# A change to a kernel

A Trainium2 kernel in raw Bass. Each change is traced through the code before it is run; then its result is given, and at the end why.

## The inputs

From the reference program:

~~~python
D_MODEL = 1024
BATCH = 1
SEQ = 256
DEPTH = 2
HEAD_DIM = 64
A_HEADS = 8
A_KV = 2
B_HEADS = 8
B_KV = 2
C_HEADS = 16
D_FF = 2816
GRID_W = 64
Q_BLOCK = 128
WINDOW = 128
NA_KH = 8
NA_KW = 16
ROPE_THETA = 10000.0
EPS = 1e-6
EVEN_IN = (A_HEADS + 2 * A_KV + B_HEADS + 2 * B_KV) * HEAD_DIM
EVEN_OUT = (A_HEADS + B_HEADS) * HEAD_DIM
ODD_IN = 3 * C_HEADS * HEAD_DIM
ODD_OUT = C_HEADS * HEAD_DIM
NEG_INF = -1e30
DEPTH_2 = 1
N_ATTN_HEADS = 8
ATTN_HEAD_DIM = 64
ATTN_WIDTH = N_ATTN_HEADS * ATTN_HEAD_DIM
N_REC_HEADS = 4
REC_HEAD_DIM = 128
REC_WIDTH = N_REC_HEADS * REC_HEAD_DIM
D_MIX = ATTN_WIDTH + REC_WIDTH
IN_COLS = 3 * ATTN_WIDTH + N_ATTN_HEADS + 4 * REC_WIDTH
CONV_WIDTH = 3
FOX_BLOCK = 128
HGRN_CHUNK = 64
LN_EPS = 1e-5
RMS_EPS = 1e-6
DEEPNORM_ALPHA = (2.0 * DEPTH_2) ** 0.25
DEEPNORM_BETA = (8.0 * DEPTH_2) ** -0.25
_drawn_inputs = setup_inputs
def setup_inputs(seed=0):
    out = dict(first_inputs(seed))
    for name, value in second_inputs(seed + 1).items():
        if name != "x":
            out[name + "_2"] = value
    return out
def setup_inputs(seed=0):
    import zlib
    import numpy as np
    out = dict(_drawn_inputs(seed))
    spreads = {}
    factors = {'a_q_norm': 6.509,
     'a_k_norm': 7.196,
     'b_sink': 8.0,
     'c_rel_bias': 3.087,
     'fox_f_bias_2': 4.666,
     'fox_norm_g_2': 3.433,
     'hgrn_norm_g_2': 6.089,
     'ln_mix_b_2': 2.846,
     'conv_b_2': 8.0,
     'ln_ffn_b_2': 2.737}
    for name, (base, spread) in spreads.items():
        noise = np.random.default_rng([zlib.crc32(name.encode()), seed]).standard_normal(out[name].shape)
        drawn = base * np.exp(spread * noise) if base else spread * noise
        out[name] = __import__('jax').numpy.asarray(drawn.astype(out[name].dtype))
    for name, factor in factors.items():
        out[name] = (out[name] * factor).astype(out[name].dtype)
    return out
~~~

## The kernel

This version passes the check below. Parts that the changes do not touch are left out, as marked.

~~~python
from contextlib import ExitStack
import numpy as np
import concourse.bass as bass
from concourse import mybir
F32 = mybir.dt.float32
F32R = mybir.dt.float32r
I32 = mybir.dt.int32
U32 = mybir.dt.uint32
ACT = mybir.ActivationFunctionType
ALU = mybir.AluOpType
AX_X = mybir.AxisListType.X
P = 128
S = 256
TB = S // P
DM = 1024
KC = DM // P
FF = 2816
UNIT = 2048
RING = 3
# ... lines 20 to 25 left out
HD = 64
SCALE = HD ** -0.5
GRID_W = 64
NA_KW = 16
# ... lines 30 to 34 left out
C_IDENT = 0
# ... lines 36 to 42 left out
def constant_table():
# ... lines 44 to 66 left out
    first = np.clip(c - NA_KW // 2, 0, GRID_W - NA_KW)
# ... lines 68 to 76 left out
        for part in range(2):
# ... lines 78 to 82 left out
def build(nc, io, out):
    ctx = ExitStack()
    with ctx:
# ... lines 86 to 91 left out
        def sem(name):
            return ctx.enter_context(nc.semaphore(name))
        raw = [sb(f"raw{n}", [P, UNIT]) for n in range(RING)]
        w_hi = [sb(f"w_hi{n}", [P, UNIT], F32R) for n in range(RING)]
        w_lo = [sb(f"w_lo{n}", [P, UNIT], F32R) for n in range(RING)]
        X = sb("x_tok", [P, TB, DM])
# ... lines 98 to 129 left out
        PS = ctx.enter_context(nc.psum_tensor("ps", [P, 8, 512], F32))
        ident = consts[:, C_IDENT:C_IDENT + P]
# ... lines 132 to 203 left out
        w_landed = [sem(f"w_landed{n}") for n in range(RING)]
        w_hi_ready = sem("w_hi_ready")
        w_lo_ready = sem("w_lo_ready")
# ... lines 207 to 222 left out
        def split_hi(act, n, i=0):
# ... lines 224 to 226 left out
            act.wait_ge(w_landed[slot], 16 * i + 16 * loads(n))
            if n >= RING:
                act.wait_ge(w_released, 3 * i + (n - RING + 1))
            act.activation(w_hi[slot][:, :], raw[slot][:, :], ACT.Copy).then_inc(w_hi_ready, 1)
        def split_lo(dve, n, i=0):
            if isinstance(i, int) and n + 3 * i >= TOTAL_UNITS:
                return
            slot = n % RING
            dve.wait_ge(w_hi_ready, 3 * i + (n + 1))
            dve.tensor_tensor(w_lo[slot][:, :], raw[slot][:, :], w_hi[slot][:, :].bitcast(F32),
                              ALU.subtract).then_inc(w_lo_ready, 1)
# ... lines 238 to 261 stand in the diff
                sp.wait_ge(w_lo_ready, 3 * i + (n - RING + 1))
            sp.dma_start(view(raw[slot]), src).then_inc(w_landed[slot], 16)
        def feat_view(w):
            return w[:, :].rearrange("p (k n) -> p k n", k=KC)
# ... lines 266 to 273 left out
        def load_ranges(sp, n, w, half, cols):
            slot = n % RING
            sp.wait_ge(w_lo_ready, n - RING + 1)
            for a, col in enumerate(cols):
                sp.dma_start(tok_view(raw[slot])[:, :, 256 * a:256 * a + 256],
                             w[half * 512:(half + 1) * 512, col:col + 256].rearrange("(k p) n -> p k n", p=P))\
                  .then_inc(w_landed[slot], 16)
        def down_src(w, row):
            return w[bass.ds(row, 256), :].rearrange("(k p) n -> p k n", p=P)
        def three(mm, o, ahi, alo, bhi, blo, first, last):
            mm(o, ahi, bhi, start=first, stop=False)
# ... lines 285 to 287 left out
        def feat_unit(pe, n, bank, i=0, ready=None, between=None, parts=(0, 1)):
            slot = n % RING
            if 0 in parts:
                pe.wait_ge(w_lo_ready, 3 * i + (n + 1))
            for t in parts:
                if between is not None and t == 1:
                    between(pe)
                for k in range(KC):
                    if ready is not None and t == 0:
                        ready(pe, k)
                    a, b = feat_view(w_hi[slot]), feat_view(w_lo[slot])
# ... lines 299 to 303 left out
        def feat_unit_first(pe, n, bank, norm):
# ... lines 305 to 307 left out
            else:
                pe.wait_ge(w_lo_ready, n + 1)
            a, b = feat_view(w_hi[slot]), feat_view(w_lo[slot])
            for half in range(2):
                if n == 0 and half == 1:
                    pe.wait_ge(w_lo_ready, 1)
# ... lines 314 to 337 left out
        def wide_unit(pe, n, bank, i=0, between=None):
            slot = n % RING
            pe.wait_ge(w_hi_ready, 3 * i + (n + 1))
# ... lines 341 to 344 left out
            pe.wait_ge(w_lo_ready, 3 * i + (n + 1))
# ... lines 346 to 348 left out
        def wide_unit_first(pe, n, norm):
            slot = n % RING
            pe.wait_ge(w_lo_ready, n + 1)
# ... lines 352 to 362 left out
        def wide_unit_start(pe, norm):
            for half in range(2):
                ks = range(4 * half, 4 * half + 4)
                pe.wait_ge((start_hi, w_hi_ready)[half], 1)
# ... lines 367 to 370 left out
                pe.wait_ge((start_lo, w_lo_ready)[half], 1)
# ... lines 372 to 374 left out
        def wide_unit_halves(pe, n, norm):
            slot = n % RING
            pe.wait_ge(w_lo_ready, n + 1)
# ... lines 378 to 396 left out
        def feat_unit_halves(pe, n, bank, norm):
            slot = n % RING
            pe.wait_ge(w_lo_ready, n + 1)
# ... lines 400 to 421 left out
        def weight_fill(pe, n, count):
            slot = n % RING
            pe.wait_ge(w_lo_ready, n + 1)
            for _ in range(count):
                pe.matmul(PS[:, 3, :], w_hi[slot][:, 0:P], w_hi[slot][:, 0:512], start=True, stop=True)
        def tok_unit(pe, n, half, banks, ready=None, done=None, between=None, parts=(0, 1), src=None, off=0,
# ... lines 428 to 430 left out
            if 0 in parts:
                pe.wait_ge(w_lo_ready, n + 1)
# ... lines 433 to 447 left out
        def tok_quarters(pe, n, banks, ready, src, pos, phase, order, done):
            slot = n % RING
            hi, lo = src
            if 0 in pos:
                pe.wait_ge(w_lo_ready, n + 1)
# ... lines 453 to 464 left out
        def down_unit(pe, n, first, last_unit, i=0, between=None):
            hi, lo = (gu_last_hi, gu_last_lo) if last_unit else (gu_hi, gu_lo)
            slot = n % RING
            pe.wait_ge(w_lo_ready, 3 * i + (n + 1))
# ... lines 469 to 502 left out
        class LateNorm:
# ... lines 504 to 514 left out
            def x_wait(self, eng, q):
                if self.at:
                    eng.wait_ge(self.x_ready, 4 * self.at - 4 + q + 1)
                else:
                    eng.wait_ge(x_in[QUARTERS[q][1]], 16)
# ... lines 520 to 523 left out
            def pe_turn(self, pe, q):
                tb, half = QUARTERS[q]
                self.x_wait(pe, q)
                if self.banks[q] in self.banks[:q]:
                    pe.wait_ge(self.lo, 16 * self.at + 4 * self.banks.index(self.banks[q]) + 4)
                for k in range(4):
                    kk = 4 * half + k
                    m = pe.transpose(self.sums(q, k), X[:, tb, kk * P:(kk + 1) * P], ident)
                m.then_inc(self.turned, 1)
            def ready(self, pe, k):
                pe.wait_ge(self.lo, 16 * self.at + (5 + k if k < 4 else 9 + k))
            def act_square(self, act, q):
                tb, half = QUARTERS[q]
                self.x_wait(act, q)
                f = slice(half * 512, (half + 1) * 512)
                act.activation(XN[:, tb, f], X[:, tb, f], ACT.Square, scale=1.0 / 32.0,
                               accum_out=ss[:, 2 * half + tb:2 * half + tb + 1]).then_inc(self.square, 1)
            def act_hi(self, act, q):
                tb, half = QUARTERS[q]
                act.wait_ge(self.turned, 4 * self.at + q + 1)
                for k in range(4):
                    kk = 4 * half + k
                    m = act.activation(h_hi[:, kk, tb * P:(tb + 1) * P], self.sums(q, k), ACT.Copy,
                                       scale=self.gain_col(kk))
                m.then_inc(self.hi, 1)
# ... lines 549 to 554 left out
            def dve_lo(self, dve, q):
                tb, half = QUARTERS[q]
                dve.wait_ge(self.hi, 4 * self.at + q + 1)
                for k in range(4):
                    kk = 4 * half + k
                    at = slice(tb * P, (tb + 1) * P)
                    dve.scalar_tensor_tensor(h_lo[:, kk, at], self.sums(q, k), self.gain_col(kk),
                                             h_hi[:, kk, at].bitcast(F32), ALU.mult, ALU.subtract).then_inc(self.lo, 1)
# ... lines 563 to 577 left out
            def pe_wide(self, pe):
                self.wait_rs(pe)
                for tb in range(TB):
                    m = pe.transpose(PS[:, self.wide_bank, tb * P:(tb + 1) * P], rs_tok[:, tb:tb + 1].to_broadcast([P, P]), ident)
                m.then_inc(self.wide_turned, 1)
            def act_wide(self, act):
                act.wait_ge(self.wide_turned, self.wides)
                act.activation(rs_wide[:, :], PS[:, self.wide_bank, 0:S], ACT.Copy).then_inc(self.wide_ready, 1)
# ... lines 586 to 589 left out
        class Norm:
# ... lines 591 to 598 left out
            def pe_turn(self, pe, q):
                tb, half = QUARTERS[q]
                pe.wait_ge(self.normed, self.at * 4 + q + 1)
                for k in range(4):
                    kk = 4 * half + k
                    m = pe.transpose(PS[:, self.banks[q], k * P:(k + 1) * P], self.src[:, tb, kk * P:(kk + 1) * P], ident)
                m.then_inc(self.turned, 1)
# ... lines 606 to 634 left out
        class Ffn:
# ... lines 636 to 645 left out
            def __init__(self, at, name, wg, wu, wd, norm, after, conv=False):
                self.u0, self.b = first_unit[name], at * FF_STEPS
                self.wg, self.wu, self.wd, self.norm, self.conv = wg, wu, wd, norm, conv
                self.after, self.banks_before = after, 3 * at
                if conv:
# ... lines 651 to 654 left out
            def sp(self, sp):
                u = self.u0
                if u:
                    load_unit(sp, u, feat_src(self.wg, 0), feat_view)
                load_unit(sp, u + 1, feat_src(self.wu, 0), feat_view)
                load_unit(sp, u + 2, feat_src(self.wg, 256), feat_view)
                load_unit(sp, u + 3, feat_src(self.wu, 256), feat_view)
                load_unit(sp, u + 4, down_src(self.wd, 0), down_view)
                with sp.Fori(0, FF_STEPS - 2) as i:
                    load_unit(sp, u + 5, feat_src(self.wg, i * 256 + 512), feat_view, i)
                    load_unit(sp, u + 6, feat_src(self.wu, i * 256 + 512), feat_view, i)
                    load_unit(sp, u + 7, down_src(self.wd, i * 256 + 256), down_view, i)
                load_unit(sp, u + 3 * FF_STEPS - 1, down_src(self.wd, FF - 256), down_view)
            def pe(self, pe, following=None):
                u = self.u0
                if self.conv:
                    wide_unit_halves(pe, u, self.norm)
                    self.up(pe, u + 1, 1, 0, None)
                else:
                    if u == 0:
# ... lines 675 to 681 stand in the diff
                down_unit(pe, u + 4, True, False)
                with pe.Fori(0, FF_STEPS - 2) as i:
                    self.up(pe, u + 5, 0, i, i + 2)
                    self.up(pe, u + 6, 1, i, i + 2)
# ... lines 686 to 688 left out
                def turns(pe, q):
                    if q:
                        following.pe_turn(pe, q - 1)
                down_unit(pe, u + 3 * FF_STEPS - 1, False, True, between=None if following is None else turns)
                if following is not None:
                    following.pe_turn(pe, 2)
            def up(self, pe, n, which, i, free, between=None):
                if free is not None:
                    pe.wait_ge(self.gate_added if which == 0 else self.up_added, free + self.b)
                wide_unit(pe, n, 2 * which, i, between=between)
            def act_second_halves(self, act, which, at):
                act.wait_ge(w_released, self.u0 + 1 + which + at)
                o = (conv_u[:, which] if self.conv else (ffn_act, ffn_up)[which]).rearrange("p (t s) -> p t s", t=2)
                act.activation(o, PS[:, 2 * which:2 * which + 2, S:2 * S], ACT.Copy)                   .then_inc((self.gate_second, self.up_second)[which], 1)
            def add_halves(self, dve, which, i):
                dve.wait_ge((self.gate_second, self.up_second)[which], i + (self.b + 1))
                o = (conv_u[:, which] if self.conv else (ffn_act, ffn_up)[which]).rearrange("p (t s) -> p t s", t=2)
                dve.tensor_tensor(o, PS[:, 2 * which:2 * which + 2, 0:S], o, ALU.add)                   .then_inc((self.gate_added, self.up_added)[which], 1)
# ... lines 707 to 729 left out
                m.then_inc(self.a_conv if which == 0 else self.u_conv, 1)
            def act_step(self, act, i, first):
                u, r = self.u0, (0 if first else i - 1)
# ... lines 733 to 745 stand in the diff
                self.act_second_halves(act, 1, at_u)
                if self.conv:
                    self.conv_tap2(act, 1, i)
# ... lines 749 to 755 left out
                if not first and split_first:
                    split_hi(act, u + 6, i=r)
                act.wait_ge(self.gu_done, i + (self.b + 1))
                if not first and not last:
                    act.wait_ge(w_released, u + 3 * r + 5)
                hi = gu_last_hi if last else gu_hi[:, :, :]
                act.activation(hi, ffn_gu.rearrange("p (t s) -> p t s", t=2), ACT.Copy)\
# ... lines 763 to 765 left out
            def act(self, act):
                self.act_step(act, 0, True)
                self.act_step(act, 1, False)
                with act.Fori(1, FF_STEPS - 2) as i:
                    self.act_step(act, i + 1, False)
                self.act_step(act, FF_STEPS - 1, False)
# ... lines 772 to 779 stand in the diff
                    if first:
                        self.norm.wait_wide(dve)
                    dve.wait_ge(self.gate_added, i + (self.b + 1))
                    gate = ffn_act.rearrange("p (t s) -> p t s", t=2)
                    self.norm.scale(dve, gate, gate).then_inc(self.gate_scaled, 1)
                split_lo(dve, u + 3 if first else u + 5, i=r)
                self.add_halves(dve, 1, i)
                if self.conv:
# ... lines 788 to 790 left out
                    if not first:
                        dve.wait_ge(self.gulo_done, i + self.b)
                    dve.tensor_tensor(ffn_gu, ffn_act, ffn_up, ALU.mult).then_inc(self.gu_done, 1)
                else:
                    dve.wait_ge(self.up_added, i + (self.b + 1))
                    dve.wait_ge(self.act_done, i + (self.b + 1))
                    if not first:
# ... lines 798 to 801 left out
                if not first and split_first:
                    split_lo(dve, u + 6, i=r)
                dve.wait_ge(self.guhi_done, i + (self.b + 1))
                hi, lo = (gu_last_hi, gu_last_lo) if last else (gu_hi[:, :, :], gu_lo[:, :, :])
                dve.tensor_tensor(lo, ffn_gu.rearrange("p (t s) -> p t s", t=2), hi.bitcast(F32), ALU.subtract)\
                   .then_inc(self.gulo_done, 1)
                if not split_first:
                    split_lo(dve, u + 6, i=r)
            def dve(self, dve, then=None, following=None):
                self.dve_step(dve, 0, True)
                if not self.conv:
# ... lines 813 to 816 left out
                if not self.conv:
# ... lines 818 to 834 left out
        class OutProj:
# ... lines 836 to 839 left out
            def sp(self, sp):
                for j in range(4):
                    rows = j // 2 if self.passes is None else self.passes[j // 2][0]
# ... lines 843 to 885 left out
        class Proj:
# ... lines 887 to 926 left out
            def pe(self, pe, n, parts=(0, 1)):
# ... lines 928 to 940 left out
                elif isinstance(chunk, Proj.Feat):
                    feat_unit(pe, self.u0 + n, chunk.bank, ready=ready, parts=parts,
                              between=self.norm.pe_wide if self.feat_first and n == 1 else None)
                else:
                    tok_unit(pe, self.u0 + n, j, (chunk.bank, chunk.bank + 1), ready=ready, parts=parts,
                             between=turn if self.late and n == 0 else second_bank if j == 0 and second_free else None)
# ... lines 947 to 950 left out
            def act(self, act, n, split=True):
# ... lines 952 to 959 left out
                if self.late and isinstance(chunk, Proj.Feat):
                    act.wait_ge(self.dve_out, c + 1)
                    act.activation(chunk.out, chunk.scaled, ACT.Copy).then_inc(self.act_out, 1)
# ... lines 963 to 969 left out
                elif chunk.lo is not None:
                    act.activation(chunk.out, src, ACT.Copy).then_inc(self.act_out, 1)
                else:
                    act.activation(chunk.out[:, 0, :], src[:, 0, :], ACT.Copy).then_inc(self.act_out, 1)
            def dve(self, dve, n, split=True):
# ... lines 975 to 996 left out
                if chunk.lo is not None:
                    dve.tensor_tensor(chunk.lo, src, chunk.out.bitcast(F32), ALU.subtract).then_inc(self.dve_out, 1)
# ... lines 999 to 1006 left out
        class Attention:
# ... lines 1008 to 1080 left out
            def pe_turn(self, pe, g):
                pe.wait_ge(self.scaled, g + 1)
                self.pe_blocks(pe, g)
# ... lines 1084 to 1171 left out
            def act_turned(self, act, g):
# ... lines 1173 to 1176 left out
                act.activation(hi[:, 0:n], bank[:, 0:n], ACT.Copy).then_inc(self.pt_hi_ready, 1)
# ... lines 1178 to 1184 left out
            def halves(self, pair):
                for a in range(2):
                    rows = slice(a * HD, (a + 1) * HD)
# ... lines 1188 to 1196 left out
            def act_out(self, act, pair):
                act.wait_ge(self.out_ready, 2 * pair + 2)
                if self.outs is not None:
                    hi, _, src = self.outs(pair)
                    act.activation(hi, src, ACT.Copy).then_inc(self.hi, 1)
# ... lines 1202 to 1217 left out
            def dve_out(self, dve, pair):
                dve.wait_ge(self.hi, pair + 1)
                if self.outs is not None:
                    hi, lo, src = self.outs(pair)
                    dve.tensor_tensor(lo, src, hi.bitcast(F32), ALU.subtract).then_inc(self.lo, 1)
# ... lines 1223 to 1286 left out
        class EvenTurn:
# ... lines 1288 to 1310 left out
            def act_banded_q(self, act):
                self.unit_done(act, 1)
                self.proj.norm.wait_rs(act)
                act.activation(even_q_raw[:, 1, :], PS[:, 7, :], ACT.Copy, scale=rs_tok[:, 1:2]).then_inc(self.banded_q_in, 1)
# ... lines 1315 to 1319 left out
            def act_v(self, act):
                act.wait_ge(self.kv_in, TB)
                for twin in range(2):
                    act.activation(even_v_hi[:, :, :, twin], even_v_src, ACT.Copy).then_inc(self.v_hi, 1)
# ... lines 1324 to 1380 left out
            def pool_v(self, pool):
                for twin in range(2):
                    pool.wait_ge(self.v_hi, twin + 1)
                    pool.tensor_tensor(even_v_lo[:, :, :, twin], even_v_src, even_v_hi[:, :, :, twin].bitcast(F32),
                                       ALU.subtract).then_inc(self.v_lo, 1)
# ... lines 1386 to 1443 left out
            def pe_turn(self, pe, n):
                if n == 0:
                    pe.wait_ge(self.banded_q, 1)
                    pe.wait_ge(self.rotated, 1)
                elif n == 1:
                    pe.wait_ge(self.banded_k, 1)
                else:
                    pe.wait_ge(self.axial, TB)
                    pe.wait_ge(self.att.max_ready, 8)
                    pe.wait_ge(self.att.pt_lo_ready, 8)
                for slot in ((0, 1, 2, 3), (4,), (0, 1, 2, 3, 4))[n]:
                    bank = self.BANKS[slot // 2]
                    for tb in range(TB):
                        m = pe.transpose(PS[:, bank, (slot % 2) * S + tb * P:(slot % 2) * S + (tb + 1) * P],
                                         R[:, tb, slot * P:(slot + 1) * P], ident)
                    if slot % 2 or slot == 4:
                        m.then_inc(self.turned, 1)
# ... lines 1461 to 1467 left out
            def act_turn(self, act, n):
                for at, br, j in self.groups(n):
                    hi, _, src = self.place(br, j)
                    act.wait_ge(self.turned, at + 1)
                    act.activation(hi, src, ACT.Copy).then_inc(self.act_read, 1)
            def dve_turn(self, dve, n):
                for at, br, j in self.groups(n):
                    hi, lo, src = self.place(br, j)
                    dve.wait_ge(self.act_read, at + 1)
                    dve.tensor_tensor(lo, src, hi.bitcast(F32), ALU.subtract).then_inc(self.dve_read, 1)
# ... lines 1478 to 1490 left out
        def stats_of(dve, ready):
            def stats(q, tb, half):
                dve.wait_ge(ready, q + 1)
                dve.bn_stats(bn[:, tb, half, :], X[:, tb, half * 512:(half + 1) * 512]).then_inc(stats_done, 1)
            return stats
        def layer_norm(dve, at, g, b, rows_in, done, norm=None):
# ... lines 1497 to 1546 left out
        class FoxGates:
# ... lines 1548 to 1562 left out
            def pool_load(self, pool):
                pool.wait_ge(bias_masked, 1)
                pool.dma_start(wf, io["w_in_2"][0, :, FA:FA + 8].rearrange("(k p) n -> p k n", p=P)).then_inc(self.wf_in, 16)
# ... lines 1566 to 1570 left out
            def act_wf(self, act):
                act.wait_ge(self.wf_in, 16)
                act.wait_ge(self.wf_zero, 1)
                act.activation(self.groups(wf_hi), self.source(), ACT.Copy).then_inc(self.wf_hi, 1)
            def pool_wf(self, pool):
                pool.wait_ge(self.wf_hi, 1)
                pool.tensor_tensor(self.groups(wf_lo), self.source(), self.groups(wf_hi).bitcast(F32),
                                   ALU.subtract).then_inc(self.wf_lo, 1)
# ... lines 1579 to 1601 left out
            def pe_bias(self, pe, j, o):
                for tb, at in enumerate((0, S)):
                    n = (tb + 1) * P
                    for a in range(2):
                        rows = slice(64 * a, 64 * a + 40)
                        pe.matmul(o[a][:, at:at + n], fox_query[rows, tb * P:(tb + 1) * P], fox_key[rows, j, 0:n],
                                  start=tb == 0, stop=False, skip_group_check=True)
        class Recurrence:
# ... lines 1610 to 1628 left out
            def pool(self, pool):
                pool.memset(hg_st[:, :, :], 0.0).then_inc(self.st_zero, 1)
                pool.wait_ge(self.b_ready, 1)
                for n, m in enumerate((64,) + LEVELS):
# ... lines 1633 to 1643 left out
                    pool.tensor_tensor(d.rearrange("p (c w) -> p c w", w=w), b.rearrange("p (c w) -> p c w", w=w),
                                       ref.to_broadcast([P, 1024 // w, w]), ALU.subtract).then_inc(self.d_ready, 1)
# ... lines 1646 to 1663 left out
            def dve_gates(self, dve):
# ... lines 1665 to 1668 left out
                dve.tensor_tensor(hg_k, hg_k, hg_d, ALU.subtract).then_inc(self.k_arg, 1)
# ... lines 1670 to 1843 left out
        n_ffn1_0 = LateNorm(0, first_unit["ffn1_0"] + 1, 0, wides=1, **after_out)
# ... lines 1845 to 1869 left out
        def even_outs(pair):
            rows = slice((pair % 2) * HD, (pair % 2 + 1) * HD)
# ... lines 1872 to 1878 left out
        def odd_slot(g, slot, tokens):
            rows = slice((g % 2) * HD, (g % 2 + 1) * HD)
            return QK_hi[rows, slot, tokens], odd_lo(slice(slot, slot + 1))[rows, 0, tokens]
        def fox_part(g, slot, lo, tokens):
            rows = slice((g % 2) * HD, (g % 2 + 1) * HD)
# ... lines 1884 to 1896 left out
        att_fox = Attention("att_fox", 8,
                            lambda g, tb: fox_part(g, 0, fox_q_lo, slice(tb * P, (tb + 1) * P)),
                            lambda g: fox_part(g, 4, fox_k_lo, slice(0, S)),
# ... lines 1900 to 1902 left out
        even_in = Proj("even_in", io["even_w_in"][0], n_mix_0,
                       [Tok(768, 6, 0, None), Tok(512, 4, 0, None, ranges=(512, 1280)), Tok(0, 6, 0, None)])
        even_turn = EvenTurn(even_in, att_even)
        def odd_qk(first, j, bank, free):
            at = slice(first + 2 * j, first + 2 * j + 2)
            return Feat((first // 8) * DM + j * 256, bank, free, QK_hi[:, at, :], odd_lo(at), odd_scaled(at))
        def odd_v(c, bank, free):
            f = slice(c * 512, (c + 1) * 512)
            return Tok(2 * DM + c * 512, bank, free, V_hi[:, :, f], odd_v_lo[:, :, f])
        odd_in = Proj("odd_in", io["odd_w_qkv"][0], n_mix_1,
                      [odd_qk(0, 0, 6, 0), odd_qk(8, 0, 7, 0), odd_qk(0, 1, 6, 1), odd_qk(8, 1, 7, 2), odd_v(0, 4, 0),
                       odd_qk(0, 2, 6, 3), odd_qk(8, 2, 7, 4), odd_v(1, 6, (6, 7)), odd_qk(0, 3, 6, 8), odd_qk(8, 3, 7, 8)])
        def rec_feat(col, j, bank, free, slot, lo=None):
            at = slice(slot + 2 * j, slot + 2 * j + 2)
# ... lines 1917 to 1919 left out
        rec_in = Proj("rec_in", io["w_in_2"][0], n_emb,
# ... lines 1921 to 1928 left out
        ffn1_0 = Ffn(0, "ffn1_0", io["ffn1_w_gate"][0], io["ffn1_w_up"][0], io["ffn1_w_down"][0], n_ffn1_0, n_mix_0.x_ready)
        even_out = OutProj("even_out", io["even_w_out"][0], att_even.ready, n_ffn2_0.x_ready, 0, ((6, 7), (5, 1)),
                           passes=((1, (banded_hi, banded_lo)), (0, (h_hi, h_lo))))
        ffn2_0 = Ffn(1, "ffn2_0", io["ffn2_w_gate"][0], io["ffn2_w_up"][0], io["ffn2_w_down"][0], n_ffn2_0, n_ffn1_1.x_ready)
        ffn1_1 = Ffn(2, "ffn1_1", io["ffn1_w_gate"][1], io["ffn1_w_up"][1], io["ffn1_w_down"][1], n_ffn1_1, n_mix_1.x_ready)
        odd_out = OutProj("odd_out", io["odd_w_out"][0], att_odd.ready, n_ffn2_1.x_ready, 1, ((6, 7), (0, 1)),
                          src=(QK_hi[:, 0:KC, :], T_r))
        ffn2_1 = Ffn(3, "ffn2_1", io["ffn2_w_gate"][1], io["ffn2_w_up"][1], io["ffn2_w_down"][1], n_ffn2_1, final_x)
# ... lines 1937 to 1945 stand in the diff
        EVEN_TENSOR = steps("unit-0 unit-1 unit-2 rows-0 unit-3 rope_turn-0 first-4 rope_turn-1 second-4 scores-0 first-5 "
                            "scores-1 second-5 scores-2 turn-0 values-0 turn-1 scores-3 values-1 turn-2 values-2 turn-3 "
                            "rope_turn-2 values-3 scores-4 out_first-0 scores-5 turn-4 out_second-0 scores-6 values-4 turn-5 "
                            "scores-7 out_first-1 turn-6 values-5 out_second-1 values-6 turn-7 values-7 out_early-2 "
# ... lines 1950 to 1959 left out
        ODD_TENSOR = steps("unit-0 unit-1 unit-2 scores-0 unit-3 unit-4 turn-0 scores-1 unit-5 unit-6 values-0 scores-2 "
                           "turn-1 unit-7 values-1 scores-3 turn-2 unit-8 scores-4 values-2 turn-3 unit-9 scores-5 values-3 "
                           "turn-4 unit-10 unit-11 values-4 turn-5 scores-6 first-0 scores-7 values-5 turn-6 out-0 values-6 "
# ... lines 1963 to 1968 left out
        ODD_VECTOR = steps("split_lo-2 unit-0 unit-1 split_lo-3 max-0 unit-2 split_lo-4 split_lo-5 exp-0 unit-3 split_lo-6 "
                           "max-1 unit-5 exp-1 lo-0 split_lo-7 max-2 lo-1 split_lo-8 unit-6 exp-2 split_lo-9 unit-7 out_lo-0 "
                           "max-3 lo-2 exp-3 max-4 split_lo-10 exp-4 lo-3 out_lo-1 unit-9 out_lo-2 split_lo-11 lo-4 max-5 "
                           "unit-10 split_lo-12 out_lo-3 exp-5 unit-11 split_lo-13 lo-5 max-6 exp-6 out_lo-4 max-7 out_lo-5 "
# ... lines 1973 to 1976 left out
        REC = steps("split_hi-2 split_lo-2 unit-0 fox_gates-0 split_hi-3 fox_z-0 gates_first-0 split_lo-3 unit-1 "
                    "gates-0 split_hi-4 split_lo-4 unit-2 k-0 split_hi-5 chunk_exps-0 fox_chain-0 unit-3 silu_q-0 "
                    "chunks-0 split_lo-5 unit-4 diag-0 mm64-0 read64-0 diag_read-0 split_hi-6 split_lo-6 first-5 "
                    "mm128-0 read128-0 level-0 split_hi-7 split_lo-7 fox_decay-0 second-5 level_mm-0 level-1 "
                    "level_read-0 first-6 scores-0 max-0 exp-0 second-6 level_mm-1 level-2 level_read-1 split_hi-8 "
                    "split_lo-8 first-7 second-7 turn-0 hi-0 lo-0 level_mm-2 level-3 level_read-2 split_hi-9 "
                    "split_lo-9 first-8 values-0 scores-1 max-1 exp-1 second-8 level_mm-3 level-4 level_read-3 turn-1 "
                    "hi-1 lo-1 split_hi-10 split_lo-10 first-9 values-1 second-9 level_mm-4 level-5 level_read-4 "
                    "split_hi-11 split_lo-11 scores-2 max-2 exp-2 first-10 level_mm-5 level_read-5 turn-2 hi-2 lo-2 "
                    "second-10 scores-3 max-3 exp-3 split_hi-12 split_lo-12 unit-11 values-2 turn-3 split_hi-13 "
                    "split_lo-13 hi-3 lo-3 split_hi-14 split_lo-14 silu_gate-0 first-12 values-3 fox_out-0 second-12 "
                    "unit-13 split_hi-15 gated-0 split_lo-15 rec_mm-0 rec_sums-0 rec_out-0 rec_proj-0 proj_first-1 "
                    "gated-1 rec_proj-1 rec_proj-2 rec_proj-3")
        REC_NEEDS = {("scores", 0): 6, ("values", 0): 7, ("scores", 2): 9}
        x_in = [sem(f"x_in{tb}") for tb in range(TB)]
# ... lines 1992 to 2007 left out
        conv_rows = pt_sb[0:44, 0, :, :].rearrange("p a b -> p (a b)").rearrange("p (a n) -> p a n", a=4)
        block = ctx.enter_context(nc.Block())
        @block.sync
# ... lines 2011 to 2020 stand in the diff
            ffn2_0.sp(sp)
            ffn1_1.sp(sp)
            odd_in.sp(sp)
# ... lines 2024 to 2028 left out
            for q, (tb, half) in enumerate(QUARTERS):
                sp.wait_ge(out_x, q + 1)
                f = slice(half * 512, (half + 1) * 512)
                sp.dma_start(out[0, tb * P:(tb + 1) * P, f], X[:, tb, f]).then_inc(out_stored, 16)
            sp.wait_ge(out_stored, 16 * 4)
        @block.gpsimd
        def _(pool):
            def load_rel(part):
                for b in range(2):
                    src = bass.AP(tensor=io["c_rel_bias"].tensor, offset=8 * part * REL_H * REL_W + (5 - b) * REL_W - 48,
# ... lines 2039 to 2045 stand in the diff
            pool.dma_start(conv_rows[:, 3, :], io["conv_b_2"][0].rearrange("(k n) -> k n", n=P)).then_inc(rows_in, 16)
            pool.dma_start(sink[:, :], io["b_sink"][0].partition_broadcast(P)).then_inc(sink_in, 16)
            pool.memset(no_mask, 0.0).then_inc(even_turn.zeroed, 1)
            pool.memset(fbias[:, :], 0.0).then_inc(fox.zeroed, 1)
            pool.wait_ge(fox.zeroed, 1)
            for g in range(4):
                pool.dma_start(fbias[32 * g:32 * g + 8, :], io["fox_f_bias_2"][0].rearrange("(h a) -> h a", a=1))\
                    .then_inc(fox.bias_in, 16)
            pool.dma_start(qk_gain[:, 0], io["a_q_norm"][0].partition_broadcast(P)).then_inc(even_turn.const, 16)
            pool.dma_start(qk_gain[:, 1], io["a_k_norm"][0].partition_broadcast(P)).then_inc(even_turn.const, 16)
# ... lines 2056 to 2070 left out
            pool.dma_start(mix_gain[:, 0:512], io["fox_norm_g_2"][0].partition_broadcast(P)).then_inc(gain_in, 16)
            pool.dma_start(mix_gain[:, 512:1024], io["hgrn_norm_g_2"][0].partition_broadcast(P)).then_inc(gain_in, 16)
# ... lines 2073 to 2094 left out
            pool.dma_start(rowvec[:, 0, :], io["final_norm"].partition_broadcast(P)).then_inc(vec_in, 16)
            pool.dma_start(rowvec[:, 1, :], io["ln_emb_g_2"].partition_broadcast(P)).then_inc(vec_in, 16)
            pool.dma_start(V[:, 0, :], io["ln_emb_b_2"].partition_broadcast(P)).then_inc(vec_in, 16)
# ... lines 2098 to 2101 left out
            pool.dma_start(rowvec[:, 1, :], io["ln_mix_b_2"][0].partition_broadcast(P)).then_inc(vec2_in, 16)
            rec_out.pool(pool)
            pool.wait_ge(att_fox.out_ready, 8)
            pool.dma_start(rowvec[:, 0, :], io["ln_mix_g_2"][0].partition_broadcast(P)).then_inc(vec2_in, 16)
            pool.wait_ge(n_conv.normed, 3 * 4)
            pool.dma_start(rowvec[:, 0, :], io["ln_ffn_g_2"][0].partition_broadcast(P)).then_inc(vec3_in, 16)
            pool.dma_start(rowvec[:, 1, :], io["ln_ffn_b_2"][0].partition_broadcast(P)).then_inc(vec3_in, 16)
            pool.wait_ge(vec3_in, 32)
        @block.scalar
        def _(act):
            for n, name in enumerate(("ffn1_norm", "mix_norm", "ffn2_norm")):
                act.dma_start(g_rows[16 * n:16 * (n + 1), :], io[name].rearrange("l (k p) -> (l k) p", p=P))\
# ... lines 2114 to 2128 stand in the diff
            act.wait_ge(sink_in, 16)
            for what, n in EVEN_SCALAR:
                if what == "split_hi":
                    split_hi(act, even_in.u0 + n)
# ... lines 2133 to 2191 left out
                    n_gated.act(act, half=n)
                elif what == "rec_proj":
                    rec_proj.act(act, n)
            n_conv.act(act)
# ... lines 2196 to 2208 stand in the diff
            n_mix_0.dve(dve)
            dve.wait_ge(sink_in, 16)
            dlink(dve, dve.tensor_scalar(neg_sink[:, :], sink[:, :], -1.0, None, ALU.mult))
            dve.wait_ge(even_turn.zeroed, 1)
            for what, n in EVEN_VECTOR:
                if what == "split_lo":
                    split_lo(dve, even_in.u0 + n)
                elif what == "rows":
# ... lines 2217 to 2241 left out
            for what, n in ODD_VECTOR:
                if what == "unit":
                    odd_in.dve(dve, n, split=False)
                elif what == "split_lo":
                    split_lo(dve, odd_in.u0 + n)
# ... lines 2247 to 2255 left out
            for what, n in REC:
                if what in ("unit", "second"):
                    rec_in.dve(dve, n, split=False)
                elif what == "split_lo":
                    split_lo(dve, rec_in.u0 + n)
# ... lines 2261 to 2288 left out
                elif what == "rec_proj":
                    rec_proj.dve(dve, n, stats_of(dve, mixed_x))
            layer_norm(dve, 1, rowvec[:, 0, :], rowvec[:, 1, :], vec2_in, n_conv.normed, n_conv)
            conv_ffn.dve(dve, stats_of(dve, conv_x))
# ... lines 2293 to 2306 stand in the diff
                    even_turn.pe_unit_ready(pe, n)
                    even_in.pe(pe, n, parts=(0, 1) if what == "unit" else (0,))
                elif what == "second":
                    even_in.pe(pe, n, parts=(1,))
                elif what == "rows":
# ... lines 2312 to 2316 left out
                elif what == "rope_turn":
                    even_turn.pe_turn(pe, n)
# ... lines 2319 to 2341 left out
            for what, n in ODD_TENSOR:
                if what == "unit":
                    odd_in.pe(pe, n)
                elif what == "first":
# ... lines 2346 to 2405 left out
def kernel(**inputs):
# ... lines 2407 to 2411 left out
    arrays, io = {}, {}
    for name in _INS + ["consts"]:
# ... lines 2414 to 2420 left out
        io[name] = nc.dram_tensor(f"in_{name}_dram", a.shape, _mybir.dt.from_np(a.dtype), kind="ExternalInput").ap()
# ... lines 2422 to 2425 left out
~~~

## The check

Each version is built for the chip and then run in the instruction-level simulator with its race detector on. The run must end, and the outputs must be finite and agree with the reference within bounds. A version can fail by a data race, a semaphore race, a deadlock, NaN or inf, wrong values, a read of memory that it has not written, or a refusal by the build. The simulator fills memory that was never written with NaN and refuses most reads of bytes that still belong to an earlier tile.

## Change 1, to the kernel above

~~~diff
--- before.py
+++ after.py
@@ -238,24 +238,28 @@
         start_in = sem("start_in")
         start_hi = sem("start_hi")
         start_lo = sem("start_lo")
-        def split_hi_start(act, part):
-            f = slice(part * UNIT // 2, (part + 1) * UNIT // 2)
-            act.wait_ge(start_in, 16)
-            act.activation(w_hi[0][:, f], raw[0][:, f], ACT.Copy).then_inc(start_hi, 1)
-        def split_hi_start_pool(pool, part):
-            f = slice(part * UNIT // 2, (part + 1) * UNIT // 2)
-            pool.wait_ge(w_landed[0], 16)
-            pool.tensor_copy(w_hi[0][:, f], raw[0][:, f]).then_inc(w_hi_ready, 1)
-        def split_lo_start(dve, part):
-            f = slice(part * UNIT // 2, (part + 1) * UNIT // 2)
-            dve.wait_ge((start_hi, w_hi_ready)[part], 1)
+        START = [slice(part * UNIT // 2, (part + 1) * UNIT // 2) for part in range(2)]
+        def split_start_pool(pool):
+            f = START[0]
+            pool.wait_ge(start_in, 16)
+            pool.tensor_copy(w_hi[0][:, f], raw[0][:, f]).then_inc(start_hi, 1)
+            pool.wait_ge(start_hi, 1)
+            pool.tensor_tensor(w_lo[0][:, f], raw[0][:, f], w_hi[0][:, f].bitcast(F32),
+                               ALU.subtract).then_inc(start_lo, 1)
+        def split_hi_start(act):
+            f = START[1]
+            act.wait_ge(w_landed[0], 16)
+            act.activation(w_hi[0][:, f], raw[0][:, f], ACT.Copy).then_inc(w_hi_ready, 1)
+        def split_lo_start(dve):
+            f = START[1]
+            dve.wait_ge(w_hi_ready, 1)
+            dve.wait_ge(start_lo, 1)
             dve.tensor_tensor(w_lo[0][:, f], raw[0][:, f], w_hi[0][:, f].bitcast(F32),
-                              ALU.subtract).then_inc((start_lo, w_lo_ready)[part], 1)
-        def load_start(sp, w):
-            for part in range(2):
-                rows = slice(part * DM // 2, (part + 1) * DM // 2)
-                sp.dma_start(feat_view(raw[0])[:, 4 * part:4 * part + 4, :],
-                             w[rows, 0:256].rearrange("(k p) n -> p k n", p=P)).then_inc((start_in, w_landed[0])[part], 16)
+                              ALU.subtract).then_inc(w_lo_ready, 1)
+        def load_start(sp, w, part):
+            rows = slice(part * DM // 2, (part + 1) * DM // 2)
+            sp.dma_start(feat_view(raw[0])[:, 4 * part:4 * part + 4, :],
+                         w[rows, 0:256].rearrange("(k p) n -> p k n", p=P)).then_inc((start_in, w_landed[0])[part], 16)
         def load_unit(sp, n, src, view, i=0):
             slot = n % RING
             if n >= RING:
@@ -675,7 +679,9 @@
                         wide_unit_start(pe, self.norm)
                     else:
                         wide_unit_first(pe, u, self.norm)
-                    self.up(pe, u + 1, 1, 0, None, between=self.norm.pe_wide)
+                    self.up(pe, u + 1, 1, 0, None, between=self.norm.pe_wide if u else None)
+                    if u == 0:
+                        self.norm.pe_wide(pe)
                 self.up(pe, u + 2, 0, 0, 1)
                 self.up(pe, u + 3, 1, 0, 1)
                 pe.wait_ge(self.gulo_done, self.b + 1)
@@ -733,13 +739,15 @@
                 if first:
                     at_g, at_u = 0, 0
                     split_hi(act, u + 2)
-                    if not self.conv:
+                    if not self.conv and u:
                         self.norm.act_wide(act)
                 else:
                     at_g = 3 * r + 2
                     at_u = 3 * r + 2
                     split_hi(act, u + 4, i=r)
                 self.act_second_halves(act, 0, at_g)
+                if first and u == 0:
+                    self.norm.act_wide(act)
                 if self.conv:
                     self.conv_tap2(act, 0, i)
                 split_hi(act, u + 3 if first else u + 5, i=r)
@@ -772,8 +780,12 @@
                 split_hi(act, self.u0 + 3 * FF_STEPS + 1)
             def dve_step(self, dve, i, first):
                 u, r = self.u0, (0 if first else i - 1)
-                split_lo(dve, u + 2 if first else u + 4, i=r)
-                self.add_halves(dve, 0, i)
+                if first and u == 0:
+                    self.add_halves(dve, 0, i)
+                    split_lo(dve, u + 2)
+                else:
+                    split_lo(dve, u + 2 if first else u + 4, i=r)
+                    self.add_halves(dve, 0, i)
                 if self.conv:
                     self.conv_taps(dve, 0, i)
                 else:
@@ -1937,9 +1949,10 @@
         rec_proj = OutProj("rec_out", io["w_o_2"][0], n_gated.ready, mixed_x, 2, ((4, 5), (6, 7)), alpha=ALPHA)
         w_up = io["w_up_2"][0]
         conv_ffn = Ffn(4, "conv_ffn", w_up[:, 0:FF], w_up[:, FF:2 * FF], io["w_down_2"][0], n_conv, conv_x, conv=True)
+        fill_zero = sem("fill_zero")
         def start_fill(pe, count):
             for n in range(count):
-                pe.transpose(PS[:, 7, 0:P], ident, ident)
+                pe.matmul(PS[:, 7, :], w_hi[1][:, 0:P], w_hi[1][:, 0:512], start=True, stop=True)
         def steps(text):
             return [(what, int(n)) for what, n in (x.split("-") for x in text.split())]
         AXIAL_BY_POOL = False
@@ -2011,10 +2024,10 @@
         def _(sp):
             for half in range(2):
                 f = slice(half * 512, (half + 1) * 512)
-                if half == 1:
+                sp.dma_start(X[:, :, f], io["x"][0, :, f].rearrange("(t p) n -> p t n", p=P)).then_inc(x_in[half], 16)
+                if half == 0:
                     sp.dma_start(ident, io["consts"][:, 0:P]).then_inc(ident_in, 16)
-                sp.dma_start(X[:, :, f], io["x"][0, :, f].rearrange("(t p) n -> p t n", p=P)).then_inc(x_in[half], 16)
-            load_start(sp, io["ffn1_w_gate"][0])
+                load_start(sp, io["ffn1_w_gate"][0], half)
             ffn1_0.sp(sp)
             even_in.sp(sp)
             even_out.sp(sp)
@@ -2039,7 +2052,7 @@
                                   ap=[[1, GRID_W], [REL_H * REL_W, 8], [1, REL_N]])
                     pool.dma_start(rel_rows[b * GRID_W:(b + 1) * GRID_W, :].rearrange("p (h n) -> p h n", h=8), src)\
                         .then_inc(bias_in, 16)
-            split_hi_start_pool(pool, 1)
+            split_start_pool(pool)
             pool.wait_ge(w_lo_ready, 4)
             pool.dma_start(consts[:, P:], io["consts"][:, P:C_N]).then_inc(consts_in, 16)
             pool.dma_start(conv_rows[:, 0:3, :], io["conv_w_2"][0].rearrange("a (k n) -> k a n", n=P)).then_inc(rows_in, 16)
@@ -2114,15 +2127,15 @@
                     .then_inc(g_rows_in, 16)
             act.wait_ge(ident_in, 16)
             act.activation(mv[:, :, 0], ident[:, 0:2], ACT.Copy)
+            for q in range(2):
+                n_ffn1_0.act_square(act, q)
             act.wait_ge(g_ready, 1)
-            for part in range(2):
-                n_ffn1_0.act_hi(act, 2 * part)
-                n_ffn1_0.act_hi(act, 2 * part + 1)
-                if part == 0:
-                    split_hi_start(act, part)
+            for q in range(4):
+                n_ffn1_0.act_hi(act, q)
+            split_hi_start(act)
             act.wait_ge(w_hi_ready, 1)
             split_hi(act, 1)
-            for q in range(4):
+            for q in range(2, 4):
                 n_ffn1_0.act_square(act, q)
             ffn1_0.act(act)
             n_mix_0.act(act)
@@ -2196,13 +2209,13 @@
             conv_ffn.act(act)
         @block.vector
         def _(dve):
+            dve.memset(w_hi[1][:, 0:512].bitcast(F32), 0.0).then_inc(fill_zero, 1)
             dve.wait_ge(g_turned, 1)
             dve.tensor_copy(gcol[:, :], PS[:, 6, 0:6 * KC]).then_inc(g_ready, 1)
             dve.wait_ge(g_ready, 1)
-            for part in range(2):
-                n_ffn1_0.dve_lo(dve, 2 * part)
-                n_ffn1_0.dve_lo(dve, 2 * part + 1)
-                split_lo_start(dve, part)
+            for q in range(4):
+                n_ffn1_0.dve_lo(dve, q)
+            split_lo_start(dve)
             split_lo(dve, 1)
             n_ffn1_0.dve_rs(dve)
             ffn1_0.dve(dve, following=n_mix_0)
@@ -2293,14 +2306,16 @@
             layer_norm(dve, 2, rowvec[:, 0, :], rowvec[:, 1, :], vec3_in, out_x)
         @block.tensor
         def _(pe):
+            pe.wait_ge(fill_zero, 1)
+            start_fill(pe, 6)
             pe.wait_ge(ident_in, 16)
-            for q in range(2):
-                n_ffn1_0.pe_turn(pe, q)
+            n_ffn1_0.pe_turn(pe, 0)
             pe.wait_ge(g_rows_in, 16 * 3)
             pe.transpose(PS[:, 6, 0:6 * KC], g_rows, consts[0:6 * KC, C_IDENT:C_IDENT + 6 * KC]).then_inc(g_turned, 1)
+            n_ffn1_0.pe_turn(pe, 1)
+            start_fill(pe, 4)
             for q in range(2, 4):
                 n_ffn1_0.pe_turn(pe, q)
-            start_fill(pe, 8)
             ffn1_0.pe(pe, following=n_mix_0)
             for what, n in EVEN_TENSOR:
                 if what in ("unit", "first"):
~~~

### Trace

1. Hunks in order.
 - The start of unit 0 is recast. `split_start_pool` makes both hi and lo of columns 0:1024 of slot 0, `split_hi_start` (act) makes hi of 1024:2048, and `split_lo_start` (dve) makes lo of that half. `load_start` takes a part.
 - `Ffn.pe`: for u == 0, `pe_wide` moves from inside unit 1 to after it.
 - `act_step`: for u == 0, `act_wide` moves after `act_second_halves`.
 - `dve_step`: `add_halves` goes before `split_lo(2)`.
 - `start_fill` becomes a matmul on `w_hi[1]` into all of bank 7, with a new semaphore `fill_zero`.
 - sync: load order. gpsimd: the new call.
 - scalar: two squares move early, with one `split_hi_start`.
 - vector: a memset of `w_hi[1][:, 0:512]`, then four `dve_lo`, then one `split_lo_start`.
 - tensor: fills of 6 and 4, with the gain transpose placed between turns 0 and 1.

2. Loads. sync issues X half 0 (`x_in[0]`), ident, weight part 0 (`start_in`), X half 1 (`x_in[1]`), weight part 1 (`w_landed[0]`). Each semaphore gets one increment of 16 from its own DMA, and each wait is for 16, so no wait can be met by another transfer. Part 0 fills `feat_view` k 0:4. With n = 256 those are columns 0:1024, matching `START[0]`; part 1 matches `START[1]`.

3. Can pool read its own unfinished hi half? The GPSIMD page of the Trainium skill warns that consecutive Pool instructions are no barrier between cores. Here each core reads only its own partitions, and the code also has `pool.wait_ge(start_hi, 1)` between the copy and the subtract. Operands: SBUF only, fp32 minus a bitcast fp32 into F32R, the same form as `pool_v`. That closes.

4. Slot 0 counts. `w_hi_ready` goes 0→1 from act's second half, then 1→2 from `split_hi(act, 1)`, both on act and separated by `act.wait_ge(w_hi_ready, 1)`. `w_lo_ready` goes to 1 from dve's second half, then 2 from `split_lo(dve, 1)`. Does `w_lo_ready` 1 cover pool's half? `split_lo_start` has `dve.wait_ge(start_lo, 1)` first, so it does.
 PE in `wide_unit_start` waits `(start_hi, w_hi_ready)[half]` and `(start_lo, w_lo_ready)[half]`, which name exactly the producers of each half.

5. Reuse of slot 0. The load of unit 3 waits `w_lo_ready` ≥ 1. At that point pool's copy and subtract are done (`start_lo`), act's read is done (`w_hi_ready` 1 was waited on by dve), and dve's read is done. `split_hi(act, 3)` waits `w_released` ≥ 1, so PE has finished with `w_hi[0]`, and PE had waited on both lo halves. No reader is left behind.

6. The fill. `dve.memset(w_hi[1][:, 0:512].bitcast(F32), 0.0)` writes all partitions. PE waits `fill_zero` and reads 0:128 and 0:512, all inside that range, so no unwritten byte is read. Output is 512 fp32, one bank, with `start=True`.
 Who overwrites `w_hi[1]`? `split_hi(act, 1)` follows `act_hi(3)` on act, which waits `turned` 4. `pe_turn(3)` is behind both fills on PE, and the TensorE page states that matmuls complete in program order. Thus all ten fills have read, and the memset is ordered through them.
 The matmul takes F32R operands whose zeros were written as F32. Whether the builder objects is not shown, and the Trainium skill does not say; zero needs no rounding.

7. Bank 7. The old fill ran after all four turns into bank 7, columns 0:P, with no wait on the readers of the turns. A norm bank at 7 would have been overwritten while act and dve read it, so bank 7 is not a turn bank. The second fill between turns 1 and 2 therefore hits no live data. `wide_bank` is unseen, but `pe_wide` comes later on the same queue.

8. The gain transpose now precedes turn 1. Could `banks[1]` be 6, giving a PE write against dve's read of `PS[:, 6, 0:6 * KC]`? Before the change turn 1 came first and the transpose would have landed on unread sums. Bank 6 is thus not turn 1's. Turns 2 and 3 keep their place after it. Its operands wait on `ident_in` and `g_rows_in`.

9. Opening cycle. PE: fills need only dve's first instruction. Turn 0, gains, turn 1, the fill, turn 2 (perhaps waiting `lo` ≥ 4). act: squares 0 and 1 need `x_in` only, if the quarters run half 0 first; otherwise they need `x_in[1]`, which also comes unconditionally. Then `g_ready`, `act_hi(0)` on `turned` 1. dve: gcol, then `dve_lo(0)` on `hi` 1 gives `lo` 4. Turn 2 can go, and the same holds for 3. dve has no start split among its four lows. No cycle appears.

10. Early squares. They write `XN` and `ss` before `g_ready`. X is waited for by `x_wait`. `square` still gets four increments in q order from one engine. Could `XN` share bytes with `g_rows`, which is passed as a bare view to the transpose? The squares formerly stood after `g_ready`, and are now unordered against the gain transpose. Where `g_rows` lies is in left-out lines, so nothing printed shows an overlap; it stays an open but unshown risk.

11. Reordered FFN step 0, u = 0. dve: `split_lo(1)` gives `w_lo_ready` 2, `dve_rs`, then `add_halves` waits `gate_second` 1. act: `split_hi(2)` needs `w_landed[2]` only, then `act_second_halves` waits `w_released` 1, from PE's unit 0. So `gate_second` comes, dve adds, `gate_added` = 1, then `split_lo(2)` on `w_hi_ready` 3, already given.
 PE: unit 1 needs hi 2 and lo 2, then `pe_wide` needs rs, which dve issued earlier. act's `act_wide` waits `wide_turned` 1, then `split_hi(3)`. dve's `wait_wide` follows. Unit 2 waits `gate_added` 1 and `w_lo_ready` 3. Every wait points backwards.

12. Does the later `pe_wide` collide? While it writes `wide_bank`, act may read banks 0 and 1, and dve also. In the earlier code it wrote after unit 0 had filled those banks and before they were read, so banks 0 and 1 would have lost the gate; banks 2 and 3 were live in unit 1. `wide_bank` is elsewhere. Its next users, such as `down_unit`, come after `gulo_done`, which follows dve's scaling by `rs_wide`.

13. Later steps. For i = 1 and middle trips `first` is false, so the dve order is the old one. For blocks with u > 0, `self.norm.pe_wide if u else None` and `not self.conv and u` keep the old path. The conv block has u > 0 and skips it too. `act_wide` and `pe_wide` each run once per block.

14. Weighing. The riskiest shown access is the fill's read of `w_hi[1]` against act's later write, closed by `act.wait_ge(self.turned, 4 * self.at + q + 1)`. Next is the partial w_lo signal, closed by `dve.wait_ge(start_lo, 1)`. The residue is unseen storage of `g_rows` (a race, if it overlaps) and the builder's view of an F32 memset feeding F32R. The forecast is a pass.

Verdict before the run: it passes the check (chance of passing: 79 in 100).

### Result

The version passed the check.

## Why change 1 passed

A near version failed with a data race:

~~~text
RaceCondition: Single-core race (core 0)
WRITE(raw0) without proper synchronization with prior op READ(raw0) which is Pool instruction #7, but this WRITE is only synchronized with Pool instructions through #4. The current op is SDMA packets on HWDGE queue of SP (qSPDynamicHW) engines 0,1,2,3,4,5,6,7,8,9,10,11,12,13,14,15 (#7 on engine 0).
Prior Instruction I-398 :  PL TensorTensor wait:S[start_hi]>=1 out=[dt.float32r@w_lo0_set:[[2048, 128], [1, 1024]]] in=[dt.float32@raw0_set:[[2048, 128], [1, 1024]], dt.float32@w_hi0_set:[[2048, 128], [1, 1024]]] op=AluOpType.subtract  update:S[start_lo]++1
[cut]
~~~

From that version to this one:

~~~diff
--- before.py
+++ after.py
@@ -254,4 +254,5 @@
             f = START[1]
             dve.wait_ge(w_hi_ready, 1)
+            dve.wait_ge(start_lo, 1)
             dve.tensor_tensor(w_lo[0][:, f], raw[0][:, f], w_hi[0][:, f].bitcast(F32),
                               ALU.subtract).then_inc(w_lo_ready, 1)
~~~

The easiest place to break is reuse of `raw[0]`. `split_start_pool` now reads columns 0:1024 on Pool for the `w_lo` subtract and signals only `start_lo`. The sync engine's load of unit 3 into that slot waits on `w_lo_ready` ≥ 1 (3 − `RING` + 1), an increment made by dve's subtract of columns 1024:2048. That increment covers Pool's read only because `split_lo_start` first executes `dve.wait_ge(start_lo, 1)`.

The near version lacks exactly that line. There dve waits only for `w_hi_ready` ≥ 1, which comes from act. `w_lo_ready` can then reach 1 while Pool is still subtracting. The message names the pair: a WRITE(raw0) on `qSPDynamicHW` against Pool #7, `TensorTensor`, reading columns 0:1024 and updating `start_lo`. PE's own wait on `start_lo` orders PE, not the load.

Before the change dve did both subtracts in its own queue and incremented `w_lo_ready` with the second; it had also waited for both hi copies, so the one count spoke for all readers of `raw[0]`.

The rule, from the code and the message: the count that frees a slot for the next load, or the counts together where the load waits for several, must follow every compute engine's reads of it. The simulator pass settles nothing about the chip.

The trace in hindsight. The forecast was right. Step 4 decided it by quoting `dve.wait_ge(start_lo, 1)`; step 5 drew the consequence for the reload, and step 14 ranked it second.

Two false statements. Step 2: "Each semaphore gets one increment of 16" fails for `w_landed[0]`, which unit 3's load raises again; that load waits for `w_lo_ready` 1, so the first wait is still safe. Step 13: "each run once per block" fails for the conv block, which runs neither, as the same step says.

Steps 7, 8 and 12 inferred banks from the earlier order; step 10 left the place of `g_rows` open. The pass settles the F32 memset doubt of step 6 for this check, and step 10's race: none was reported.

To carry over. When part of a ring slot's work moves to another engine with its own semaphore, check that the count which lets the next DMA overwrite the slot is raised only after that engine's last read, not only that the consumer of the result waits for it.
